# A change to a kernel

A Trainium2 kernel in raw Bass. Each change is traced through the code before it is run; then its result is given, and at the end why.

## The inputs

From the reference program:

~~~python
D_MODEL = 1024
BATCH = 1
SEQ = 1024
DEPTH = 1
DEC_BATCH = 8
DEC_SEQ = 8
PAST_LEN = 4096
PAGE_SIZE = 128
POOL_WINDOWS = (2, 4, 8, 16)
POOL_GROUPS = len(POOL_WINDOWS)
POOL_GROUP_DIM = D_MODEL // 8
POOL_DIM = POOL_GROUPS * POOL_GROUP_DIM
POOL_STATE = max(POOL_WINDOWS) - 1
N_HEADS = 8
QK_NOPE = 64
QK_ROPE = 32
QK_HEAD = QK_NOPE + QK_ROPE
V_HEAD = 64
Q_LORA = 384
KV_LORA = 256
ATTN_DIM = N_HEADS * V_HEAD
ROPE_THETA = 10000.0
SCALE = QK_HEAD ** -0.5
Q_BLOCK = 128
NEG = -1e30
N_BRANCH = 2
OFF_KV = Q_LORA
OFF_KR = OFF_KV + KV_LORA
OFF_POOL = OFF_KR + QK_ROPE
OFF_GATE = OFF_POOL + POOL_DIM
IN_COLS = OFF_GATE + N_BRANCH * D_MODEL
PEER_HEADS = 8
PEER_NKEYS = 128
PEER_EXPERTS = PEER_NKEYS * PEER_NKEYS
PEER_QDIM = 256
PEER_HALF = PEER_QDIM // 2
PEER_TOPK = 16
PEER_BLOCK = 128
EPS = 1e-6
kernel_name = 'pool_mla_peer_hybrid_step'
~~~

The reference program's inputs, by name, type and shape:

~~~text
x_prompt: float32 [1, 1024, 1024]
x_sample: float32 [8, 8, 1024]
cache_ckv: float32 [1, 320, 128, 256]
cache_krope: float32 [1, 320, 128, 32]
state_pool: float32 [1, 8, 15, 512]
page_table: int32 [8, 32]
norm1_w: float32 [1, 1024]
w_in: float32 [1, 1024, 3232]
q_lat_norm_w: float32 [1, 384]
w_q_up: float32 [1, 384, 8, 96]
kv_lat_norm_w: float32 [1, 256]
w_uk: float32 [1, 256, 8, 64]
w_uv: float32 [1, 256, 8, 64]
q_norm_w: float32 [1, 96]
k_norm_w: float32 [1, 96]
w_attn_br: float32 [1, 512, 1024]
pool_lin_w: float32 [1, 4, 128, 128]
pool_scale: float32 [1, 512]
w_pool_br: float32 [1, 512, 1024]
w_out: float32 [1, 1024, 1024]
norm2_w: float32 [1, 1024]
peer_w_q: float32 [1, 1024, 2048]
peer_keys: float32 [1, 8, 2, 128, 128]
peer_u: float32 [1, 16384, 1024]
peer_v: float32 [1, 16384, 1024]
~~~

## The kernel

This version passes the check below. Parts that the changes do not touch are left out, as marked.

~~~python
from contextlib import ExitStack
import concourse.bass as bass
from concourse import mybir
F32 = mybir.dt.float32
U32 = mybir.dt.uint32
I32 = mybir.dt.int32
ALU = mybir.AluOpType
ACT = mybir.ActivationFunctionType
AX = mybir.AxisListType.X
ds = bass.ds
D, SEQ, DB, DQ = 1024, 1024, 8, 8
P = 128
KD = D // P
NS = DB * DQ
TOK = SEQ + NS
PT = SEQ // P
H, DN, DR, DH = 8, 64, 32, 96
QL, KL = 384, 256
G, STATE = 4, 15
PAD = 16
# ... lines 21 to 34 left out
DIAGS = 3
# ... lines 36 to 42 stand in the diff
        self.tensor = tensor
    def at(self, word, parts, *dims):
        n = 1
        for d in dims:
            n *= d
        v = self.tensor[0:parts, word:word + n]
        if len(dims) == 2:
            return v.rearrange("p (a b) -> p a b", a=dims[0])
        if len(dims) == 3:
            return v.rearrange("p (a b c) -> p a b c", a=dims[0], b=dims[1])
        return v
# ... lines 54 to 62 left out
TOP = 52400 + (16384 - SCRATCH) // 4
# ... lines 64 to 70 left out
def build(nc, I, O):
    with ExitStack() as ctx:
        ar = Arena(ctx.enter_context(nc.sbuf_tensor("arena", [P, TOP], F32)))
# ... lines 74 to 78 left out
        env = dict(nc=nc, I=I, O=O, ar=ar, C=C, const=const, ids=ar.at(LATE, P, N_IDS).bitcast(U32), gates=ar.at(LATE + N_IDS, P, N_IDS))
        for name, shape in (("new_rows", [NS, KL + DR]), ("s_dram", [ROUTES, P, 2 * NK]), ("h_dram", [TOK, D]), ("xn2_dram", [TOK, D]),
                            ("xns_dram", [P, KD, NS]), ("zls_dram", [P, G, NS]), ("qls_dram", [P, 2, H * NS]), ("qrs_dram", [DR, H * NS]),
                            ("kn_dram", [H * DN, SEQ]), ("kr_dram", [H * DR, SEQ]), ("vv_dram", [SEQ, H * DN])):
            env[name] = nc.dram_tensor(name, shape, F32, kind="Internal").ap()
        sem = lambda n: ctx.enter_context(nc.semaphore(n))
        ps = ctx.enter_context(nc.psum_tensor("ps", [P, 8, 512], F32))
# ... lines 86 to 88 left out
        for i, tiles in enumerate(GROUPS_OF):
# ... lines 90 to 94 left out
        pg = Pages(env, ex.end, sem, ps, base + 8)
        sm = Sample(env, pg.end, ex.end, sem, ps, pg, pr)
        assert sm.end <= HALO, (sm.end, HALO)
        assert sm.last_store() <= route_slot(PT * H)
        block = ctx.enter_context(nc.Block())
        after = groups[1:] + [None]
        @block.sync
        def _(sp):
            pr.sync(Now(sp), groups[0], groups[1])
# ... lines 104 to 110 stand in the diff
        def _(pool):
            main = Main("POOL", pool, ex.pool(pool))
            pg.clear(main, pr)
            main.finish()
        @block.scalar
        def _(act):
            pr.scalar(Now(act), groups[0])
# ... lines 118 to 124 stand in the diff
        def _(pe):
            pr.tensor(Now(pe), groups[0])
# ... lines 127 to 133 stand in the diff
        def _(dve):
            pr.vector(Now(dve), groups[0])
# ... lines 136 to 142 stand in the diff
    if unit >= PT * H:
# ... lines 144 to 148 left out
def paced(i, tile, tiles, base):
# ... lines 150 to 152 left out
    while True:
        g = Group(i, tile, tiles, base, rate)
        latest = route_slot(unit + 4)
        if g.last:
            latest = min(latest, route_slot(PT * H) - SAMPLE_SLOTS - (DB * GROUPS + 1) * PAGE_SLOTS - 10)
# ... lines 158 to 163 left out
        self.name, self.eng, self.program, self.at = name, eng, program, 0
    def to(self, slot):
        while self.at < slot:
            next(self.program)
            self.at += 1
        return self.eng
# ... lines 170 to 175 left out
    def to(self, slot):
        return self.eng
# ... lines 178 to 187 left out
    def at(self, name, part=0.0):
        if self.base is None:
            return 0
        return int(self.begin[name] + part * (self.end[name] - self.begin[name]))
    def after(self, name, more=0):
# ... lines 193 to 204 left out
        self.T, self.first, self.last = tiles * P, i == 0, tile0 + tiles == PT
# ... lines 206 to 254 left out
        self.at, self.after = p.at, p.after
# ... lines 256 to 259 left out
class Prompt:
    def __init__(self, env, r0, extra, sem, ps, rt, ex, groups):
        self.nc, self.I, self.O, self.C, self.env, self.ps, self.rt, self.ex, self.groups = (
            env["nc"], env["I"], env["O"], env["C"], env, ps, rt, ex, groups)
        self.ar, self.r0 = env["ar"], r0
# ... lines 265 to 267 left out
        def take(*dims):
            nonlocal w
            n = 1
            for d in dims:
                n *= d
            w += n
            return self.ar.at(w - n, P, *dims)
        self.wukT, self.qlat0, self.qrope0 = take(H, KL), take(2, H * NS), take(H * NS)
        self.us, self.uspart = take(G, DB * (STATE + DQ)), [take(DB, STATE + DQ) for _ in range(2)]
        self.rows, self.zls = take(KL + DR), take(G, NS)
# ... lines 278 to 280 left out
        (self.consts_in, self.units_in, self.x_in, self.tabs_in, self.state_in, self.ukT_in) = (
            sem("a_" + n) for n in ("consts_in", "units_in", "x_in", "tabs_in", "state_in", "ukT_in"))
        self.w_in = [sem(f"a_w_in{s}") for s in range(3)]
# ... lines 284 to 288 left out
        (self.v_done, self.v_out, self.z_done, self.lin_done, self.zl_done, self.sample_done, self.sample_out) = (
            sem("b_" + n) for n in ("v", "v_out", "z", "lin", "zl", "sample", "sample_out"))
# ... lines 291 to 295 left out
        self.gate_done, self.branch_done, self.sig_done, self.mix_done = (sem("e_" + n) for n in ("gate", "branch", "sig", "mix"))
        self.wout_in, self.res_in = [sem(f"f_wout_in{s}") for s in range(3)], sem("f_res_in")
# ... lines 298 to 302 left out
        rt.first = [self.buf(11264 + 256 * q, 2, NK) for q in range(4)]
# ... lines 304 to 311 left out
    def xnT(self, g):
# ... lines 313 to 343 left out
    def part(self, s):
# ... lines 345 to 357 left out
    def attnT(self, g):
# ... lines 359 to 367 left out
    def sig(self, g, s):
        return self.buf(16960 + 768 * s, 2, g.T)
    def prod(self, g, d):
        return self.buf(6144 + (512 * (d % 2) if g.first else 0), 2, g.T)
    def mixed(self, g):
        return self.buf(12288, KD, g.T)
    def w_out(self, g, k):
# ... lines 375 to 406 left out
    def sync(self, main, g, following):
        if g.first:
            self.begin(main, g)
        self.load_weights(main, g)
        self.keep(main, g)
        self.load_keys(main, g)
        self.load_merge(main, g)
        if g.first:
            self.keep_first(main, g, following)
            return
        self.keep_rows(main, g)
        if following is not None:
            self.begin(main, following)
        self.keep_scores(main, g)
    def begin(self, main, g):
        sp = main.to(0 if g.first else self.groups[g.i - 1].at("s1"))
        I, cols = self.I, self.cols(g)
        if g.first:
            sp.dma_start(self.xnT(g)[:, :, 0:g.T], I["xT"][:, :, cols]).then_inc(self.x_in, 16)
            sp.dma_start(self.xnT(g)[:, :, g.T:], I["xT"][:, :, SEQ:SEQ + NS]).then_inc(self.x_in, 16)
# ... lines 427 to 442 left out
    def load_item(self, sp, g, j):
        I = self.I
        src = (I["w_front"][j] if j < 11 else I["w_uk"] if j == 11 else I["w_uv"] if j == 12 else I["w_qu"][j - 13] if j < 17 else I["pool_lin"])
# ... lines 446 to 455 left out
        sp = main.to(g.after("k3"))
        sp.wait_ge(self.up_done, 10 * g.i + 4)
        self.load_item(sp, g, 14)
    def keep(self, main, g):
        O, T = self.O, g.T
        sp = main.to(g.after("k3"))
# ... lines 462 to 473 left out
        sp = main.to(g.after(f"v{g.tiles - 1}"))
# ... lines 475 to 489 left out
        sp = main.to(g.after("q5"))
# ... lines 491 to 501 left out
        sp = main.to(g.after("lin3", 1))
# ... lines 503 to 532 left out
        I, last = self.I, len(g.units) - 1
# ... lines 534 to 558 left out
        I, last = self.I, len(g.units) - 1
# ... lines 560 to 562 left out
        sp = main.to(g.after(f"a{last - 2}"))
        sp.wait_ge(self.s_done, g.unit0 + last + 1)
        sp.dma_start(self.m_ring(0), I["w_merge"][0]).then_inc(self.m_in[0], 16)
        sp = main.to(g.after("a_end"))
# ... lines 567 to 574 left out
        sp = main.to(g.after("branch6"))
# ... lines 576 to 578 left out
        sp = main.to(g.after("gate7"))
# ... lines 580 to 582 left out
        sp = main.to(g.after("branch7"))
# ... lines 584 to 588 left out
        env = self.env
# ... lines 590 to 602 left out
        sp = main.to(g.at("s0"))
# ... lines 604 to 606 left out
    def store_scores(self, sp, g, x):
        by_unit = self.env["s_dram"][0:PT * 8].rearrange("(t u) p c -> t u p c", u=8)
        j, lo, hi = g.steps[2 * x]
        i, m = j // 2 % 4, j // 8
        sp.wait_ge(self.k_out, g.sets0 + 2 * x + 2)
        for q in range(4):
            dst = by_unit[g.tile0 + lo:g.tile0 + hi, 4 * m + q, 32 * i:32 * i + 32, :].rearrange("t p c -> p t c")
            src = self.score_rows(g, x % 2)[32 * q:32 * q + 32, 0:hi - lo]
            sp.dma_start(dst, src.rearrange("p t s k -> p t (s k)")).then_inc(self.stored[x % 2], 16)
    def keep_first(self, main, g, following):
        sp, env = main.to(0), self.env
# ... lines 618 to 647 left out
        sp = main.to(g.after("s_end", 1))
        for b in range(2):
            sp.wait_ge(self.stored[b], 16 * (g.stores0 + 16))
    def tensor(self, main, g):
        if g.first:
            self.gates = self.early_gates(main.to(0), g)
        self.pe_project(main, g)
        self.pe_heads(main, g)
        self.pe_attention(main, g)
        self.pe_merge(main, g)
        self.pe_out(main, g)
        self.pe_scores(main, g)
    def early_gates(self, pe, g):
        xnT = self.xnT(g)
# ... lines 662 to 682 left out
    def pe_project(self, main, g):
        t, ps, i, N = self.nc.tensor, self.ps, g.i, g.N
        xnT = self.xnT(g)
# ... lines 686 to 695 left out
        for j in range(11):
# ... lines 697 to 711 left out
            bank = ps[:, 2 + j % 2 if j < 9 else j - 3, 0:N]
# ... lines 713 to 757 left out
        t, ps, i, N, T = self.nc.tensor, self.ps, g.i, g.N, g.T
# ... lines 759 to 843 left out
        t, ps, i = self.nc.tensor, self.ps, g.i
# ... lines 845 to 933 left out
        t, ps, i, T = self.nc.tensor, self.ps, g.i, g.T
        xnT, attnT, zl = self.xnT(g), self.attnT(g), self.zl(g)
# ... lines 936 to 956 left out
        t, ps = self.nc.tensor, self.ps
# ... lines 958 to 962 left out
        t, ps, mixed = self.nc.tensor, self.ps, self.mixed(g)
# ... lines 964 to 979 left out
        t, ps, i, mixed = self.nc.tensor, self.ps, g.i, self.mixed(g)
# ... lines 981 to 998 left out
        t, ps = self.nc.tensor, self.ps
# ... lines 1000 to 1010 left out
        for e, (j, lo, hi) in enumerate(g.steps):
# ... lines 1012 to 1033 left out
    def scalar(self, main, g):
        self.act_project(main, g)
        self.act_heads(main, g)
        self.act_attention(main, g)
        self.act_merge(main, g)
        self.act_out(main, g)
        self.act_scores(main, g)
    def act_project(self, main, g):
        s, ps, i, N = self.nc.scalar, self.ps, g.i, g.N
        xnT, sq, qlat, cT, uP = self.xnT(g), self.sq(g), self.qlat(g), self.cT(g), self.uP(g)
# ... lines 1044 to 1046 left out
        for half in range(2):
# ... lines 1048 to 1084 left out
        s, ps, i, N, T = self.nc.scalar, self.ps, g.i, g.N, g.T
        sq, raw = self.sq(g), self.raw(g)
        def square(act, u, src, rows=P):
# ... lines 1088 to 1145 left out
    def act_attention(self, main, g):
        s, ps, i = self.nc.scalar, self.ps, g.i
# ... lines 1148 to 1179 left out
        for q in range(g.tiles):
            act = main.to(g.after(f"at{q}"))
            act.wait_ge(self.at_done, g.tile0 + q + 1)
            s.activation(self.attnT(g)[:, :, q * P:(q + 1) * P], ps[:, 2 + q % 2, :].rearrange("p (k t) -> p k t", k=4), ACT.Copy,
                         scale=0.5).then_inc(self.at_out, 1)
    def early_tanh(self, act, g, d):
        act.wait_ge(self.gate_done, d + 1)
        self.nc.scalar.activation(self.early_sig(d), self.ps[:, d % 2, :].rearrange("p (a t) -> p a t", a=2), ACT.Tanh, scale=0.5).then_inc(self.sig_done, 1)
# ... lines 1188 to 1191 left out
        s, ps, i, T = self.nc.scalar, self.ps, g.i, g.T
# ... lines 1193 to 1220 left out
        s, ps = self.nc.scalar, self.ps
        for e, (j, lo, hi) in enumerate(g.steps):
# ... lines 1223 to 1236 left out
    def copy_scores(self, act, g, e):
        s, (j, lo, hi), x = self.nc.scalar, g.steps[e], e // 2
        act.wait_ge(self.k_done, e + 1)
        src = self.ps[:, self.key_bank(g, e), lo * P:hi * P]
# ... lines 1241 to 1251 left out
    def vector(self, main, g):
        self.dve_project(main, g)
        self.dve_heads(main, g)
        self.dve_attention(main, g)
        self.dve_merge(main, g)
        self.dve_out(main, g)
        self.dve_scores(main, g)
# ... lines 1259 to 1265 left out
    def dve_project(self, main, g):
        v, ps, i, N = self.nc.vector, self.ps, g.i, g.N
        xnT, qlat, cT = self.xnT(g), self.qlat(g), self.cT(g)
# ... lines 1269 to 1307 left out
    def dve_heads(self, main, g):
        v, ps, i, N = self.nc.vector, self.ps, g.i, g.N
# ... lines 1310 to 1315 left out
        for s in range(6):
            dve, bank = main.to(g.after(f"sk{s}")), ps[:, 6 + s % 2, 0:N]
# ... lines 1318 to 1330 left out
        for s in range(6):
            dve, bank = main.to(g.after(f"sq{s}")), ps[:, 6 + s % 2, 0:N]
# ... lines 1333 to 1346 left out
    def windows(self, main, g):
# ... lines 1348 to 1360 left out
        for c in range(G):
            dve = main.to(g.at(f"q{c}"))
            src, ssrc = uP[:, c, 0:PAD + T], us4[c]
            for lv in range(c + 1):
                lo, sh = (2 << lv) - 1, 1 << lv
# ... lines 1366 to 1371 left out
                src, ssrc = dst, sdst
# ... lines 1373 to 1379 left out
            lo = 2 * PAD if g.first else PAD
# ... lines 1381 to 1384 left out
        v, ps, st, n = self.nc.vector, self.ps, self.stats(), len(g.units)
# ... lines 1386 to 1414 left out
    def dve_merge(self, main, g):
        v, ps, i, T = self.nc.vector, self.ps, g.i, g.T
        mixed = self.mixed(g)
        for d in range(KD):
            prod = self.prod(g, d)
# ... lines 1420 to 1422 left out
            sig, B = (self.early_sig(d), self.branch_bank(d)) if g.first else (self.sig(g, d % 2), 6)
# ... lines 1424 to 1449 left out
        v, ps = self.nc.vector, self.ps
# ... lines 1451 to 1458 left out
        for e, (j, lo, hi) in enumerate(g.steps):
# ... lines 1460 to 1470 left out
class Route:
    def __init__(self, env, sem):
        self.nc, self.C, self.ids, self.gates, ar = env["nc"], env["C"], env["ids"], env["gates"], env["ar"]
        w = ROUTE_AT
        def take(*dims):
            nonlocal w
            n = 1
            for d in dims:
                n *= d
            w += n
            return ar.at(w - n, P, *dims)
# ... lines 1482 to 1486 left out
        self.negb, self.sm = take(1), take(1)
# ... lines 1488 to 1552 left out
class Experts:
    XBUF = 5
    def __init__(self, env, sem, ps, rt):
        self.nc, self.I, self.O, self.C, self.env, self.rt, ar = env["nc"], env["I"], env["O"], env["C"], env, rt, env["ar"]
        self.ids, self.gates = env["ids"], env["gates"]
        w = XREP
        def take(*dims):
            nonlocal w
            n = 1
            for d in dims:
                n *= d
            w += n
            return ar.at(w - n, P, *dims)
# ... lines 1566 to 1582 left out
        self.v_count, at, self.tile_counts = [], [0] * 4, []
# ... lines 1584 to 1630 left out
    def sync(self, sp):
        for k in range(SLOTS):
            if k in LOAD_AT:
                self.rt.load(sp, LOAD_AT[k])
            t, r = divmod(k, 128)
            if r == 80 and t < PT:
                rows = P if t + 1 < PT else NS
                need(sp, self.stored, 16 * t)
                sp.dma_start(self.rows[0:rows], self.env["xn2_dram"][(t + 1) * P:(t + 1) * P + rows, :]).then_inc(self.xt_in, 16)
            t, r = divmod(k - LAG, 128)
            if 0 <= t <= PT and r == (112 if t < PT else 40):
                rows = P if t < PT else NS
                sp.wait_ge(self.x_set, min(4 * t + 4, 4 * PT - 2))
                need(sp, self.stored, 16 * t)
                sp.dma_start(self.rows[0:rows, :], self.env["h_dram"][t * P:t * P + rows, :]).then_inc(self.h_in, 16)
            if 1 <= t <= PT and r == 10:
                self.store(sp, t - 1)
            yield
        self.store(sp, PT)
        sp.wait_ge(self.stored, 16 * (PT + 1))
# ... lines 1651 to 1656 left out
    def tensor(self, pe):
        for k in range(SLOTS):
            q = k - LAG
            if q >= 0 and (q + 1) % self.width(q) == 0:
                t, r, w = q // 128, q % 128, self.width(q)
                q0 = q - w + 1
                last = r == (127 if t < PT else 63)
                pe.wait_ge(self.diag_done, q // 16 + 1)
                if r == w - 1:
                    need(pe, self.collected, t)
                for j in range(w):
                    pe.wait_ge(self.v_in[(q0 + j) % VRING], 16 * ((q0 + j) // VRING + 1))
                for n in range(2):
                    for j in range(w):
                        mm = self.nc.tensor.matmul(self.acc[32 * j:32 * j + 32, n, :], self.diag[:, (q0 + j) // 16 % DIAGS, (q0 + j) % 16, :],
                                                   self.v_ring[:, (q0 + j) % VRING, n * 512:(n + 1) * 512], start=r == w - 1, stop=last)
                        if n:
                            mm.then_inc(self.v_used[j], 1)
            yield
# ... lines 1676 to 1684 left out
    def scalar(self, act):
        for k in range(SLOTS):
            if k in EXPERTS_AT:
                self.rt.softmax(act, EXPERTS_AT[k])
            if k < NU:
                u, s = divmod(k, TOPK)
                if s == 15:
                    act.wait_ge(self.act_in, u + 1)
                    self.nc.scalar.activation(self.th, self.th, ACT.Tanh, scale=0.7978845608028654 * GELU_CUBE).then_inc(self.tanh_done, 1)
            u, s = divmod(k, TOPK)
            if s == 2 and 1 <= u <= NU // 16:
                self.diagonals(act, u - 1)
            t = (k + 24) // 128
            if 1 <= t <= PT:
                for j, ahead in enumerate((24, 12, 8, 4)):
                    if k == 128 * t - ahead and j < (4 if t < PT else 2):
                        self.replicate(act, 4 * t + j)
            yield
# ... lines 1703 to 1724 left out
    def weights(self, dve, c):
# ... lines 1726 to 1729 left out
        v.scalar_tensor_tensor(out=self.wt[:, c % 2, :], in0=self.th, scalar=1.0, in1=self.a2, op0=ALU.add, op1=ALU.mult).then_inc(self.weights_done, 1)
    def diagonals(self, act, c):
# ... lines 1732 to 1734 left out
        if c >= DIAGS:
            q = 16 * (c - DIAGS) + 16
            w0 = self.width(q - 16)
            for j in range(w0):
                act.wait_ge(self.v_used[j], self.v_count[q - w0 + j])
# ... lines 1740 to 1743 left out
    def collect(self, dve, t):
# ... lines 1745 to 1749 left out
        self.nc.vector.tensor_tensor(h, h, self.acc[0:rows].rearrange("p a b -> p (a b)"), ALU.add).then_inc(self.collected, 1)
    def vector(self, dve):
        rt = self.rt
        for k in range(SLOTS):
            u, s = divmod(k, TOPK)
            if k < NU:
                self.dot(dve, k)
                if s == 15:
                    self.gelu_in(u)
            if s == 1 and 1 <= u <= NU // 16:
                self.weights(dve, u - 1)
            if k in EIGHT_AT:
                rt.top_eight(dve, EIGHT_AT[k])
            if k in SIXTEEN_AT:
                rt.top_sixteen()
            if k in PAIRS_AT:
                rt.pairs()
            if k in EXPERTS_AT:
                rt.experts(dve, EXPERTS_AT[k])
            t, r = divmod(k - LAG, 128)
            if 1 <= t <= PT and r == 2:
                self.collect(dve, t - 1)
            yield
        self.collect(dve, PT)
class Pages:
    PPB = NPAGES + 1
    def __init__(self, env, w, sem, ps, first):
        self.nc, self.I, self.C, self.env, self.first, ar = env["nc"], env["I"], env["C"], env, first, env["ar"]
        def take(parts, *dims):
            nonlocal w
            n = 1
            for d in dims:
                n *= d
            w += n
            return ar.at(w - n, parts, *dims)
# ... lines 1785 to 1809 left out
    def group(self, gi):
        b, g = divmod(gi, GROUPS)
# ... lines 1812 to 1828 left out
    def load_group(self, sp, gi):
        par = gi % 3
        need(sp, self.pv_done, gi - 2)
# ... lines 1832 to 1838 stand in the diff
        for gi in range(3):
            self.load_group(sp, gi)
        for gi in range(1, DB * GROUPS):
            b, g, par, n, at, slot = self.group(gi)
            sp = main.to(slot + PAGE_SLOTS + 1)
            if gi + 2 < DB * GROUPS:
# ... lines 1845 to 1850 stand in the diff
        for b in range(2):
# ... lines 1852 to 1863 left out
    def transposes(self, pe, j, at, par):
        t, src = self.nc.tensor, self.source(j, par)
        need(pe, self.t_out, at + j)
        for k in range(2):
            last = t.transpose(self.tp[:, k * P:(k + 1) * P], src[:, 1 + k * P:1 + (k + 1) * P], self.C["ident"])
        if j == 1:
            last = t.transpose(self.tp[:, KL:KL + P], self.ropes, self.C["ident"])
        elif j == GP:
            last = t.transpose(self.tp[0:DR, KL:KL + P], src[:, KL + 1:PGW], self.C["ident"])
        last.then_inc(self.t_done, 1)
    def keys(self, pe, j, n, at, gi, b):
# ... lines 1875 to 1890 left out
        elif j == GP:
# ... lines 1892 to 1909 left out
    def result(self, pe, b):
        need(pe, self.latT_out, b)
        pe.wait_ge(self.lat_done, b + 1)
# ... lines 1913 to 1919 stand in the diff
            b, g, par, n, at, slot = self.group(gi)
            pe = main.to(slot)
            if gi < last:
                self.group_arrived(pe, gi, b, n, par)
                self.transposes(pe, 0, at, par)
            if gi >= 2:
                self.weigh(pe, self.group(gi - 2)[3], gi - 2, (gi - 2) % 3)
            for j in range(5):
                if j == 3:
                    pe = main.to(slot + 4)
                    if 1 <= gi <= last:
                        self.spread_maxima(pe, gi - 1)
                    if b and g == 1:
                        self.result(pe, b - 1)
                pe = main.to(slot + KEY_AT[j])
                if 1 <= gi <= last and j == 1:
                    self.maxima(pe, gi - 1)
                if gi < last and j < n:
# ... lines 1938 to 1943 stand in the diff
        need(act, self.s_done, at + j - 1)
        wide = KL + P if j == 1 else KL
        last = s.activation(self.cTp[:, j % 2, 0:wide], self.tp[:, 0:wide], ACT.Copy)
# ... lines 1947 to 1949 left out
        elif j == GP:
# ... lines 1951 to 1963 left out
    def root(self, act, n, gi):
        act.wait_ge(self.norm_in, gi + 1)
        self.nc.scalar.activation(self.rk[:, 0:n, :], self.rk[:, 0:n, :], ACT.Sqrt, bias=self.C["eps"], scale=1.0 / DH).then_inc(self.norm_root, 1)
    def correct(self, act, gi):
        act.wait_ge(self.m_done, gi + 1)
        self.nc.scalar.activation(self.corr, self.m[(gi + 1) % 2], ACT.Exp, bias=self.m[gi % 2], scale=-1.0).then_inc(self.corr_done, 1)
# ... lines 1970 to 1973 left out
    def copy_result(self, act, b):
        act.wait_ge(self.latT_done, b + 1)
        for k in range(2):
# ... lines 1977 to 1983 stand in the diff
            act = main.to(slot)
            if gi < last:
                self.copy_page(act, 0, at, par)
            if 1 <= gi <= last:
                self.root(act, self.group(gi - 1)[3], gi - 1)
            for j in range(5):
                act = main.to(slot + KEY_AT[j])
                if gi < last and j < n and j + 1 < n:
                    self.copy_page(act, j + 1, at, par)
                if b and g == 1 and j == 3:
                    self.copy_result(act, b - 1)
                if 1 <= gi <= last and j == 4:
                    self.correct(act, gi - 1)
                    self.exponentials(act, self.group(gi - 1)[3], gi - 1)
                if gi < last and j < n:
# ... lines 1999 to 2004 stand in the diff
        v.memset(self.acc, 0.0)
        v.drain()
    def key_norm(self, dve, j, at):
        dve.wait_ge(self.ksq_done, at + j + 1)
        self.nc.vector.tensor_reduce(out=self.ssn[:, j, :], in_=self.sqp[:, j % 2, :].rearrange("p (h d) -> p h d", h=H), axis=AX,
                                     op=ALU.add).then_inc(self.ks_done, 1)
    def norm_sum(self, dve, n, gi):
        v = self.nc.vector
        dve.wait_ge(self.kr_sq, gi + 1)
        v.tensor_reduce(out=self.sskr[:, 0:n], in_=self.krsq[:, 0:n, :], axis=AX, op=ALU.add)
        v.drain()
        v.tensor_tensor(self.rk[:, 0:n, :], self.ssn[:, 0:n, :], self.sskr[:, 0:n].unsqueeze(2).to_broadcast([P, n, H]),
                        ALU.add).then_inc(self.norm_in, 1)
    def scale(self, dve, n, at, gi):
# ... lines 2019 to 2025 left out
        v.tensor_tensor(sc[:, 0:n, :].rearrange("p a (h q) -> p (a h) q", h=H),
                        self.small_ps[gi % 2][:, 0:n * NS].rearrange("p (a q) -> p a q", q=DQ), rkb, ALU.mult).then_inc(self.scaled, 1)
# ... lines 2028 to 2032 left out
    def new_maximum(self, dve, gi):
# ... lines 2034 to 2036 left out
        v.tensor_tensor_reduce(out=self.held, in0=self.maxT[gi % 2], in1=self.C["ones"][0:NS, :], scale=1.0, scalar=self.m[gi % 2],
                               op0=ALU.mult, op1=ALU.max, accum_out=mnew)
        v.drain()
        v.tensor_scalar(self.diag, self.C["ident"][0:NS, 0:NS], mnew, None, ALU.mult)
# ... lines 2041 to 2045 left out
    def accumulate(self, dve, gi):
# ... lines 2047 to 2049 left out
        v.scalar_tensor_tensor(out=self.acc, in0=self.acc, scalar=self.corr, in1=self.acc_ps[0:NS, 0:KL + 1], op0=ALU.mult,
                               op1=ALU.add).then_inc(self.acc_out, 1)
        v.drain()
    def divide(self, dve, b, following):
# ... lines 2054 to 2057 left out
        v.tensor_scalar(self.lat, self.acc[:, 1:KL + 1], self.rl, None, ALU.mult).then_inc(self.lat_done, 1)
# ... lines 2059 to 2065 stand in the diff
        for gi in range(last + 2):
            b, g, par, n, at, slot = self.group(gi)
            dve = main.to(slot + 1)
            if 1 <= gi <= last:
                self.scale(dve, self.group(gi - 1)[3], self.group(gi - 1)[4], gi - 1)
            if gi >= 2:
                self.accumulate(dve, gi - 2)
                if self.group(gi - 2)[3] > GP:
                    self.divide(dve, self.group(gi - 2)[0], gi - 1)
            for j in range(5):
                if 1 <= gi <= last and j == 3:
                    self.subtract(main.to(slot + 5), self.group(gi - 1)[3], gi - 1)
                dve = main.to(slot + KEY_AT[j] + 1)
                if 1 <= gi <= last and j == 1:
                    self.new_maximum(dve, gi - 1)
                if gi < last and j < n:
# ... lines 2082 to 2087 stand in the diff
        def take(*dims):
            nonlocal w
            n = 1
            for d in dims:
                n *= d
            w += n
            return ar.at(w - n, P, *dims)
        first = w
# ... lines 2096 to 2109 stand in the diff
        self.latT = pg.latT
        self.AT = pg.group(DB * GROUPS + 1)[5] + 6
        self.ps = ps
        self.uv_in, self.x_in = sem("s_uv_in"), sem("s_x_in")
        self.res_in, self.p_in, self.wout_in = pr.res_in, pr.p_in, pr.wout_in[0]
# ... lines 2115 to 2117 left out
        self.gate_done, self.branch_done, self.sig_done, self.mix_done, self.w_in = pr.gate_done, pr.branch_done, pr.sig_done, pr.mix_done, pr.m_in
        self.q_done, self.q_out, self.k_done, self.k_out = pr.q_done, pr.q_out, pr.k_done, pr.k_out
# ... lines 2120 to 2156 stand in the diff
                    sp.dma_start(self.pring[s], self.I["w_peer"][2 * h + 2 + s]).then_inc(self.p_in[s], 16)
            sp.wait_ge(self.k_out, self.s0 + h + 1)
            i, m = h % 4, h // 4
            for j in range(2):
                sp.dma_start(env["s_dram"][PT * 8 + 2 * m + j, 32 * i:32 * i + 32, :], self.out[32 * j:32 * j + 32, h % 2, :]).then_inc(self.stored[h % 2], 16)
        sp.wait_ge(self.rows_stored, self.rows0 + 32)
        for b in range(2):
            sp.wait_ge(self.stored[b], self.stored0 + H // 2 * 32)
    def tensor(self, main):
        t, ps = self.nc.tensor, self.ps
        pe = main.to(self.AT + 1)
        pe.wait_ge(self.uv_in, 16)
        pe.wait_ge(self.pg.latT_out, DB)
        for h in range(H):
            o = (h % 2) * DN
            for k in range(2):
# ... lines 2173 to 2203 stand in the diff
        last.then_inc(self.t_done, 1)
# ... lines 2205 to 2218 stand in the diff
                t.matmul(ps[0:NS, 2 + h % 2, s * P:(s + 1) * P], self.qb[:, s, :], self.pring[s][:, 8, :], start=True, stop=True).then_inc(self.k_done, 1)
    def scalar(self, main):
        s, ps = self.nc.scalar, self.ps
# ... lines 2222 to 2269 stand in the diff
            v.tensor_copy(self.out[0:NS, h % 2, :], ps[0:NS, 2 + h % 2, 0:2 * P]).then_inc(self.k_out, 1)
_OUTS = {"y_prompt": (SEQ, D), "y_sample": (NS, D), "ckvT": (P, 2, TOK), "kropeT": (DR, TOK),
         "poolT": (P, G, STATE), "poolsT": (P, G, DB, STATE)}
def constants():
# ... lines 2274 to 2282 left out
    half = DR // 2
    pos = np.concatenate([np.arange(SEQ), 4096 + np.tile(np.arange(DQ), DB)]).astype(np.float32)
    freq = np.float32(10000.0) ** (-np.arange(half, dtype=np.float32) / np.float32(half))
# ... lines 2286 to 2292 left out
def kernel(**inp):
# ... lines 2294 to 2296 left out
    A = {k: np.asarray(v) for k, v in inp.items()}
# ... lines 2298 to 2327 left out
    arrays = {
# ... lines 2329 to 2335 left out
        "w_merge": merge_w, "w_out": chunked(A["w_out"][0]), "norm2": np.tile(A["norm2_w"], (P, 1)), "w_peer": peer_w,
# ... lines 2337 to 2355 left out
~~~

## The check

Each version is built for the chip and then run in the instruction-level simulator with its race detector on. The run must end, and the outputs must be finite and agree with the reference within bounds. A version can fail by a data race, a semaphore race, a deadlock, NaN or inf, wrong values, a read of memory that it has not written, or a refusal by the build. The simulator fills memory that was never written with NaN and refuses most reads of bytes that still belong to an earlier tile.

## Change 1, to the kernel above

~~~diff
--- before.py
+++ after.py
@@ -36,7 +36,8 @@
 LAG = 20
 SLOTS = NU + LAG
 PAGE_SLOTS = 7
-SAMPLE_SLOTS = 6 + 20 + 4 * KD + 4 * H
+SAMPLE_SLOTS = 6 + 20 + 10 + 4 * H
+EARLY = 46
 KEY_AT = (1, 2, 3, 5, 6)
 class Arena:
     def __init__(self, tensor):
@@ -104,7 +105,7 @@
             main = Main("SP", sp, ex.sync(sp))
             for g, following in zip(groups[1:], after[1:]):
                 pr.sync(main, g, following)
-            pg.sync(main)
+            pg.sync(main, sm)
             sm.sync(main)
             main.finish()
         @block.gpsimd
@@ -118,7 +119,7 @@
             main = Main("ACT", act, ex.scalar(act))
             for g in groups[1:]:
                 pr.scalar(main, g)
-            pg.scalar(main)
+            pg.scalar(main, sm)
             sm.scalar(main)
             main.finish()
         @block.tensor
@@ -127,7 +128,7 @@
             main = Main("PE", pe, ex.tensor(pe))
             for g in groups[1:]:
                 pr.tensor(main, g)
-            pg.tensor(main)
+            pg.tensor(main, sm)
             sm.tensor(main)
             main.finish()
         @block.vector
@@ -136,7 +137,7 @@
             main = Main("DVE", dve, ex.vector(dve))
             for g in groups[1:]:
                 pr.vector(main, g)
-            pg.vector(main)
+            pg.vector(main, sm)
             sm.vector(main)
             main.finish()
 def found_at(unit):
@@ -1832,7 +1833,7 @@
         for j in range(GP):
             page = sp.value_load(self.table[0:1, gi * GP + j:gi * GP + j + 1], min_val=0, max_val=NPHYS - 1)
             sp.dma_start(self.pages[par][:, j, 1:PGW], self.I["cache"][ds(page, 1)].rearrange("a p c -> (a p) c")).then_inc(self.page_in[par], 16)
-    def sync(self, main):
+    def sync(self, main, sample):
         sp = main.to(self.first - 6)
         self.load_first(sp)
         self.load_new(sp, 0)
@@ -1845,6 +1846,7 @@
                 self.load_group(sp, gi + 2)
             if g == 0:
                 self.load_new(sp, b)
+            sample.load_early(sp, gi)
     def clear(self, main, prompt):
         g, pool = self.nc.gpsimd, main.to(self.first - 6)
         pool.wait_ge(prompt.k_out, steps_before(len(GROUPS_OF)))
@@ -1913,7 +1915,7 @@
         for k in range(2):
             last = self.nc.tensor.transpose(self.acc_ps[:, 320 + k * NS:320 + (k + 1) * NS], self.lat[:, k * P:(k + 1) * P], self.C["ident"][0:NS, 0:NS])
         last.then_inc(self.latT_done, 1)
-    def tensor(self, main):
+    def tensor(self, main, sample):
         main.to(self.first).wait_ge(self.loaded, 48 + 16 * GP)
         last = DB * GROUPS
         for gi in range(last + 2):
@@ -1938,6 +1940,7 @@
                     if j + 1 < n:
                         self.transposes(pe, j + 1, at, par)
                     self.keys(pe, j, n, at, gi, b)
+                sample.early_products(pe, gi, j)
     def copy_page(self, act, j, at, par):
         s = self.nc.scalar
         act.wait_ge(self.t_done, at + j + 1)
@@ -1977,7 +1980,7 @@
             dst = self.latT[:, k, :].rearrange("p (h t) -> p h t", h=H)[:, :, b * DQ:b * DQ + DQ]
             self.nc.scalar.activation(dst, self.acc_ps[:, 320 + k * NS:320 + (k + 1) * NS].rearrange("p (h q) -> p h q", h=H), ACT.Copy)
         self.nc.scalar.drain().then_inc(self.latT_out, 1)
-    def scalar(self, main):
+    def scalar(self, main, sample):
         last = DB * GROUPS
         for gi in range(last + 2):
             b, g, par, n, at, slot = self.group(gi)
@@ -1999,6 +2002,7 @@
                     self.square(act, j, at)
                     if j == n - 1:
                         self.square_rope(act, n, gi, par)
+            sample.early_tanh(act, gi)
     def start_batch(self, gi):
         v = self.nc.vector
         v.memset(self.m[gi % 2], NEG)
@@ -2059,7 +2063,7 @@
         if b + 1 < DB:
             v.drain()
             self.start_batch(following)
-    def vector(self, main):
+    def vector(self, main, sample):
         main.to(self.first)
         self.start_batch(0)
         last = DB * GROUPS
@@ -2082,6 +2086,8 @@
                     self.key_norm(dve, j, at)
                     if j == n - 1:
                         self.norm_sum(dve, n, gi)
+                if j == 0:
+                    sample.early_mix(dve, gi)
 class Sample:
     def __init__(self, env, w, over, sem, ps, pg, pr):
         self.nc, self.I, self.C, self.env, self.pg, ar = env["nc"], env["I"], env["C"], env, pg, env["ar"]
@@ -2096,14 +2102,15 @@
         lower = take(6, D)
         self.ring = [ar.at(first + s * 24 * P, P, 24, P) for s in range(2)]
         self.xnT, self.zls = take(KD, NS), take(G, NS)
-        self.mixed, self.sig, self.prod = take(KD, NS), take(2, 2 * NS), take(2, 2 * NS)
+        self.wattn = ar.at(first, P, KD * 4, P)
+        self.mixed, self.stage = take(KD, NS), take(2, KD * NS)
         self.attnT, self.st = take(4, NS), take(2)
         self.end = w
         w = over
         self.wuv, self.x, self.w2, self.xn = take(2, 512), take(D), take(D), take(D)
         upper = take(2, D)
         self.wout = [(lower[:, k, :] if k < 6 else upper[:, k - 6, :]) for k in range(KD)]
-        self.wout_parts = ((lower, 0, 6), (upper, 6, KD))
+        self.wout_parts = ((lower[:, 4:6, :], 4, 6), (upper, 6, KD), (lower[:, 0:4, :], 0, 4))
         self.pring = [take(9, P) for _ in range(2)]
         self.xn2T, self.qb, self.out = take(KD, NS), take(2, NS), take(2, 2 * NK)
         assert w <= pg.over, (w, pg.over)
@@ -2120,37 +2127,84 @@
         self.stored, self.rows_stored = pr.stored, pr.rows_stored
         self.res0, self.p0, self.wout0 = 16 * (PT + n), [peers_before(r, n) for r in range(2)], 32 * n
         self.m0, self.w0, self.s0, self.stored0, self.rows0 = KD * n, 64 * (n + 1), steps_before(n), 16 * stores_before(n), 32 * PT
+    def load_chunk(self, sp, d):
+        for lo, hi in ((0, 16), (20, 24)):
+            sp.dma_start(self.ring[d % 2][:, lo:hi, :], self.I["w_merge"][d][:, lo:hi, :]).then_inc(self.w_in[d % 2], 16)
+    def load_early(self, sp, gi):
+        if gi == EARLY - 3:
+            sp.dma_start(self.xnT, self.env["xns_dram"]).then_inc(self.x_in, 16)
+            sp.dma_start(self.zls, self.env["zls_dram"]).then_inc(self.x_in, 16)
+            for d in range(2):
+                self.load_chunk(sp, d)
+        d, half = divmod(gi - EARLY, 2)
+        if half and 0 <= d < KD:
+            sp.wait_ge(self.branch_done, self.m0 + d + 1)
+            if d + 2 < KD:
+                self.load_chunk(sp, d + 2)
+            elif d == KD - 1:
+                sp.dma_start(self.wattn.rearrange("p (d k) c -> p d (k c)", d=KD),
+                             self.I["w_merge"][:, :, 16:20, :].rearrange("d p k c -> p d (k c)")).then_inc(self.w_in[0], 16)
+    def load_out(self, sp, n):
+        part, lo, hi = self.wout_parts[n]
+        sp.dma_start(part, self.I["w_out"][:, lo:hi, :]).then_inc(self.wout_in, 16)
+    def early_products(self, pe, gi, j):
+        d, half = divmod(gi - EARLY, 2)
+        if not 0 <= d < KD:
+            return
+        t, ring, bank, s, x = self.nc.tensor, self.ring[d % 2], self.ps[:, 7, :], d % 2, 5 * half + j
+        if x == 0:
+            pe.wait_ge(self.w_in[s], self.w0 + 32 * (d // 2 + 1))
+            if d == 0:
+                pe.wait_ge(self.x_in, 32)
+            if d >= 2:
+                pe.wait_ge(self.mix_done, self.m0 + d - 1)
+        for m in (2 * x, 2 * x + 1):
+            a, k = divmod(m, KD)
+            if a < 2:
+                last = t.matmul(bank[:, (2 * s + a) * NS:(2 * s + a + 1) * NS], ring[:, m, :], self.xnT[:, k, :], start=k == 0, stop=k == KD - 1)
+            else:
+                last = t.matmul(bank[:, (4 + s) * NS:(5 + s) * NS], ring[:, 20 + k, :], self.zls[:, k, 0:NS], start=k == 0, stop=k == 3)
+        if x == 7:
+            last.then_inc(self.gate_done, 1)
+        if x == 9:
+            last.then_inc(self.branch_done, 1)
+    def early_tanh(self, act, gi):
+        d, half = divmod(gi - EARLY, 2)
+        if half and 0 <= d < KD:
+            act.wait_ge(self.gate_done, self.m0 + d + 1)
+            src = self.ps[:, 7, d % 2 * 2 * NS:(d % 2 + 1) * 2 * NS].rearrange("p (a t) -> p a t", a=2)
+            self.nc.scalar.activation(self.stage[:, :, d * NS:(d + 1) * NS], src, ACT.Tanh, scale=0.5).then_inc(self.sig_done, 1)
+    def early_mix(self, dve, gi):
+        d, half = divmod(gi - EARLY - 2, 2)
+        if not half and 0 <= d < KD:
+            dve.wait_ge(self.sig_done, self.m0 + d + 1)
+            dve.wait_ge(self.branch_done, self.m0 + d + 1)
+            pool = self.stage[:, 1, d * NS:(d + 1) * NS]
+            self.nc.vector.scalar_tensor_tensor(out=pool, in0=pool, scalar=1.0, in1=self.ps[:, 7, (4 + d % 2) * NS:(5 + d % 2) * NS],
+                                                op0=ALU.add, op1=ALU.mult).then_inc(self.mix_done, 1)
     def last_store(self):
-        return self.AT + 19 + 4 * KD + 4 * H + 1
+        return self.AT + 29 + 4 * H + 1
     def sync(self, main):
         env = self.env
-        sp = main.to(self.AT - 12)
-        sp.dma_start(self.xnT, env["xns_dram"]).then_inc(self.x_in, 16)
-        sp.dma_start(self.zls, env["zls_dram"]).then_inc(self.x_in, 16)
-        for s in range(2):
-            sp.dma_start(self.ring[s], self.I["w_merge"][s]).then_inc(self.w_in[s], 16)
         sp = main.to(self.AT)
         sp.wait_ge(self.pg.latT_out, DB)
         sp.dma_start(self.wuv, self.I["w_uv"]).then_inc(self.uv_in, 16)
         sp.dma_start(self.x[0:NS], self.I["x_tok"][SEQ:SEQ + NS, :]).then_inc(self.res_in, 16)
         sp.dma_start(self.w2, self.I["norm2"]).then_inc(self.res_in, 16)
+        for part in range(2):
+            self.load_out(sp, part)
         for s in range(2):
             sp.dma_start(self.pring[s], self.I["w_peer"][s]).then_inc(self.p_in[s], 16)
-        for d in range(2, KD):
-            sp = main.to(self.AT + 4 + 4 * (d - 1))
-            sp.wait_ge(self.branch_done, self.m0 + d - 1)
-            sp.dma_start(self.ring[d % 2], self.I["w_merge"][d]).then_inc(self.w_in[d % 2], 16)
-        sp = main.to(self.AT + 6 + 4 * KD - 4)
-        sp.wait_ge(self.branch_done, self.m0 + KD)
-        for part, lo, hi in self.wout_parts:
-            sp.dma_start(part, self.I["w_out"][:, lo:hi, :]).then_inc(self.wout_in, 16)
-        sp = main.to(self.AT + 6 + 4 * KD + 10)
+        sp = main.to(self.AT + 7)
+        sp.wait_ge(self.branch_done, self.m0 + KD + 1)
+        self.load_out(sp, 2)
+        sp = main.to(self.AT + 16 + 10)
         sp.wait_ge(self.h_out, 1)
         sp.dma_start(env["h_dram"][SEQ:SEQ + NS, :], self.x[0:NS]).then_inc(self.rows_stored, 16)
         sp.wait_ge(self.xn_done, 1)
         sp.dma_start(env["xn2_dram"][SEQ:SEQ + NS, :], self.xn[0:NS]).then_inc(self.rows_stored, 16)
         for h in range(H):
-            sp = main.to(self.AT + 19 + 4 * KD + 4 * h + 4)
+            sp = main.to(self.AT + 29 + 4 * h + 4)
             if h + 1 < H:
                 for s in range(2):
                     sp.wait_ge(self.k_done, self.s0 + 2 * h + s + 1)
@@ -2173,31 +2227,21 @@
                 last = t.matmul(ps[o:o + DN, 6, h // 2 * NS:(h // 2 + 1) * NS], self.wuv[:, k, h * DN:(h + 1) * DN], self.latT[:, k, h * NS:(h + 1) * NS],
                                 start=k == 0, stop=k == 1)
             last.then_inc(self.uv_done, 1)
+        pe = main.to(self.AT + 4)
         pe.wait_ge(self.at_out, 1)
-        pe.wait_ge(self.x_in, 32)
+        pe.wait_ge(self.w_in[0], self.w0 + 32 * (KD // 2) + 16)
         for d in range(KD):
-            pe = main.to(self.AT + 4 + 4 * d)
-            ring, bank, branch = self.ring[d % 2], ps[:, 6 + d % 2, :], ps[:, 2 + d % 2, :]
-            pe.wait_ge(self.w_in[d % 2], self.w0 + 16 * (d // 2 + 1))
-            if d >= 2:
-                pe.wait_ge(self.mix_done, self.m0 + d - 1)
-            for a in range(2):
-                for k in range(KD):
-                    last = t.matmul(bank[:, a * NS:(a + 1) * NS], ring[:, a * KD + k, :], self.xnT[:, k, :], start=k == 0, stop=k == KD - 1)
-            last.then_inc(self.gate_done, 1)
-            pe = main.to(self.AT + 4 + 4 * d + 2)
-            for a, src in enumerate((self.attnT, self.zls)):
-                for k in range(4):
-                    last = t.matmul(branch[:, a * NS:(a + 1) * NS], ring[:, 16 + 4 * a + k, :], src[:, k, 0:NS], start=k == 0, stop=k == 3)
-            last.then_inc(self.branch_done, 1)
-        pe = main.to(self.AT + 6 + 4 * KD)
-        pe.wait_ge(self.wout_in, self.wout0 + 32)
-        pe.wait_ge(self.mix_done, self.m0 + KD)
+            for k in range(4):
+                last = t.matmul(ps[:, 2, d * NS:(d + 1) * NS], self.wattn[:, 4 * d + k, :], self.attnT[:, k, 0:NS], start=k == 0, stop=k == 3)
+        last.then_inc(self.branch_done, 1)
+        pe = main.to(self.AT + 16)
+        pe.wait_ge(self.wout_in, self.wout0 + 48)
+        pe.wait_ge(self.mix_done, self.m0 + KD + 1)
         for c in range(2):
             for k in range(KD):
                 last = t.matmul(ps[0:NS, 2 + c, :], self.mixed[:, k, :], self.wout[k][:, c * 512:(c + 1) * 512], start=k == 0, stop=k == KD - 1)
         last.then_inc(self.h_done, 1)
-        pe = main.to(self.AT + 6 + 4 * KD + 11)
+        pe = main.to(self.AT + 16 + 11)
         pe.wait_ge(self.xn_done, 1)
         for k in range(KD):
             last = t.transpose(ps[:, 4, k * NS:(k + 1) * NS], self.xn[0:NS, k * P:(k + 1) * P], self.C["ident"][0:NS, 0:NS])
@@ -2205,14 +2249,14 @@
         pe.wait_ge(self.t_out, 1)
         for h in range(H):
             for s in range(2):
-                pe = main.to(self.AT + 19 + 4 * KD + 4 * h + 2 * s)
+                pe = main.to(self.AT + 29 + 4 * h + 2 * s)
                 pe.wait_ge(self.p_in[s], self.p0[s] + 16 * (h + 1))
                 if h:
                     pe.wait_ge(self.q_out, self.s0 + 2 * h + s - 1)
                 for k in range(KD):
                     last = t.matmul(ps[:, 6 + s, 0:NS], self.pring[s][:, k, :], self.xn2T[:, k, :], start=k == 0, stop=k == KD - 1)
                 last.then_inc(self.q_done, 1)
-                pe = main.to(self.AT + 19 + 4 * KD + 4 * h + 2 * s + 1)
+                pe = main.to(self.AT + 29 + 4 * h + 2 * s + 1)
                 pe.wait_ge(self.q_out, self.s0 + 2 * h + s + 1)
                 if h >= 2:
                     pe.wait_ge(self.k_out, self.s0 + h - 1)
@@ -2222,48 +2266,40 @@
         act = main.to(self.AT + 2)
         act.wait_ge(self.uv_done, H)
         s.activation(self.attnT, ps[:, 6, 0:4 * NS].rearrange("p (a b) -> p a b", a=4), ACT.Copy, scale=0.5).then_inc(self.at_out, 1)
-        for d in range(KD):
-            act = main.to(self.AT + 4 + 4 * d + 2)
-            act.wait_ge(self.gate_done, self.m0 + d + 1)
-            if d >= 2:
-                act.wait_ge(self.mix_done, self.m0 + d - 1)
-            s.activation(self.sig[:, d % 2, :], ps[:, 6 + d % 2, 0:2 * NS], ACT.Tanh, scale=0.5).then_inc(self.sig_done, 1)
-        act = main.to(self.AT + 6 + 4 * KD + 6)
+        act = main.to(self.AT + 16 + 6)
         act.wait_ge(self.h_out, 1)
         s.activation(self.xn[0:NS], self.x[0:NS], ACT.Square, accum_out=self.st[0:NS, 0:1])
         s.drain()
         s.activation(self.st[0:NS, 1:2], self.st[0:NS, 0:1], ACT.Sqrt, bias=self.C["eps"][0:NS], scale=1.0 / D).then_inc(self.std_done, 1)
-        act = main.to(self.AT + 6 + 4 * KD + 12)
+        act = main.to(self.AT + 16 + 12)
         act.wait_ge(self.t_done, 1)
         s.activation(self.xn2T.rearrange("p a b -> p (a b)"), ps[:, 4, :], ACT.Copy).then_inc(self.t_out, 1)
         for h in range(H):
             for i in range(2):
-                act = main.to(self.AT + 19 + 4 * KD + 4 * h + 2 * i + 1)
+                act = main.to(self.AT + 29 + 4 * h + 2 * i + 1)
                 act.wait_ge(self.q_done, self.s0 + 2 * h + i + 1)
                 if h:
                     act.wait_ge(self.k_done, self.s0 + 2 * h + i - 1)
                 s.activation(self.qb[:, i, :], ps[:, 6 + i, 0:NS], ACT.Copy).then_inc(self.q_out, 1)
     def vector(self, main):
         v, ps = self.nc.vector, self.ps
-        for d in range(KD):
-            dve = main.to(self.AT + 4 + 4 * d + 4)
-            dve.wait_ge(self.sig_done, self.m0 + d + 1)
-            dve.wait_ge(self.branch_done, self.m0 + d + 1)
-            v.scalar_tensor_tensor(out=self.prod[:, d % 2, :], in0=self.sig[:, d % 2, :], scalar=1.0, in1=ps[:, 2 + d % 2, 0:2 * NS], op0=ALU.add, op1=ALU.mult)
-            v.drain()
-            v.tensor_tensor(self.mixed[:, d, :], self.prod[:, d % 2, 0:NS], self.prod[:, d % 2, NS:2 * NS], ALU.add).then_inc(self.mix_done, 1)
-        dve = main.to(self.AT + 6 + 4 * KD + 5)
+        dve = main.to(self.AT + 8)
+        dve.wait_ge(self.branch_done, self.m0 + KD + 1)
+        v.scalar_tensor_tensor(out=self.stage[:, 0, :], in0=self.stage[:, 0, :], scalar=1.0, in1=ps[:, 2, :], op0=ALU.add, op1=ALU.mult)
+        v.drain()
+        v.tensor_tensor(self.mixed.rearrange("p a b -> p (a b)"), self.stage[:, 0, :], self.stage[:, 1, :], ALU.add).then_inc(self.mix_done, 1)
+        dve = main.to(self.AT + 16 + 5)
         dve.wait_ge(self.h_done, 1)
         dve.wait_ge(self.res_in, self.res0 + 32)
         x = self.x[0:NS]
         v.tensor_tensor(x, x, ps[0:NS, 2:4, :].rearrange("p a b -> p (a b)"), ALU.add).then_inc(self.h_out, 1)
-        dve = main.to(self.AT + 6 + 4 * KD + 8)
+        dve = main.to(self.AT + 16 + 8)
         dve.wait_ge(self.std_done, 1)
         v.reciprocal(self.st[0:NS, 1:2], self.st[0:NS, 1:2])
         v.drain()
         v.scalar_tensor_tensor(out=self.xn[0:NS], in0=x, scalar=self.st[0:NS, 1:2], in1=self.w2[0:NS], op0=ALU.mult, op1=ALU.mult).then_inc(self.xn_done, 1)
         for h in range(H):
-            dve = main.to(self.AT + 19 + 4 * KD + 4 * h + 4)
+            dve = main.to(self.AT + 29 + 4 * h + 4)
             dve.wait_ge(self.k_done, self.s0 + 2 * h + 2)
             if h >= 2:
                 dve.wait_ge(self.stored[h % 2], self.stored0 + 32 * (h // 2))
~~~

### Trace

1. Hunks in order.
- Constants: `SAMPLE_SLOTS` goes from 90 to 68; `EARLY = 46` is new.
- The four engine blocks hand `sm` to `Pages`.
- `Pages.sync` calls `load_early` per group, `tensor` calls `early_products` per `j`, `scalar` calls `early_tanh` per group, and `vector` calls `early_mix` at `j == 0`.
- `Sample.__init__`: `wattn` overlays the ring, `stage` replaces `sig` and `prod`, and `wout_parts` has three parts.
- New Sample methods touch bank 7, `ring`, `xnT`, `zls`, `stage`, `w_in`, `x_in`, `gate_done`, `branch_done`, `sig_done` and `mix_done`.
- The late Sample keeps one attention product in bank 2 and one mix; slot offsets shrink.

2. Slots. `last_store` was AT+84 and is now AT+62. `SAMPLE_SLOTS` falls by the same 22, so the reservation stays 6 above `last_store`. The late steps run AT+4 (product), AT+7 (load), AT+8 (mix), AT+16 (output) and AT+29 (scores), with offsets inside the last two kept.

3. Do all chunks fit the group loop? GROUPS is left out; 32 past pages in groups of GP with `j` up to 4 suggest GP = 4 and 8 groups per batch, so `last` = 64. Chunk d uses gi = 46+2d and 47+2d: 46/47, 52/53 for d = 3, 60/61 for d = 7. The mix of d runs at 48+2d, ending at 62. SP covers 1..63, the others 0..65. Negative d returns early. Every chunk runs.

4. Product indices. x = 5*half+j runs 0..9 and m runs 0..19. m 0..7 is a = 0, 8..15 is a = 1, 16..19 is a = 2 with k 0..3 reading `ring[:, 20 + k, :]`. `load_chunk` fills 0:16 and 20:24, exactly those. `gate_done` at x = 7 closes m = 15, and `branch_done` at x = 9 closes m = 19.

5. Accumulation in bank 7. Does `start=k == 0` spoil an open sum, since it clears bits over the whole bank? The three groups of a chunk follow one another on PE, and chunk d+1 starts after x = 9 of d. No bank 7 sum among the printed lines is open when another starts, and finished data are not erased.

6. Load counts. Each chunk adds 32 to `w_in[d % 2]`. For d = 0 PE wants w0+32, for d = 4 w0+96, for d = 6 w0+128. Chunk d+2 is issued after `branch_done` m0+d+1, so only one chunk per semaphore is in flight. `wattn` adds 16 after chunk 6, and PE waits `32 * (KD // 2) + 16` = 144. These agree.

7. Overlays. The ring is 6144 words; `wattn` is 8*4*128 = 4096 words from the same start. It loads after `branch_done` m0+8, when PE has finished both rings. `lower[:, 4:6, :]` is words 4096..6143, apart from `wattn`. `lower[:, 0:4, :]` loads after m0+9, the attention product's own increment. `upper` loads at AT behind `sp.wait_ge(self.pg.latT_out, DB)`, as `wuv` and `pring` do. `wout_in` collects 3*16 and PE waits +48.

8. The `wattn` transfer: destination [128, 8, 512], source `d p k c -> p d (k c)` with k and c contiguous inside 16:20, so the same shape. Row index 4*d+k matches `self.wattn[:, 4 * d + k, :]`.

9. The late mix. `stage[:, 0]` holds all eight tanh blocks; `early_mix` for d = 7 already made DVE wait for `sig_done` m0+8. It multiplies bank 2, where column block d is chunk d's attention branch. `v.drain()` stands before the add into `mixed`. Each mix has one PSUM input. `mix_done` reaches m0+9, as PE asks. Values are the old formula, split.

10. Space: `mixed`+`sig`+`prod` was 1024 words, `mixed`+`stage` is 1536, growth 2 KiB. HALO is left out, so `sm.end <= HALO` cannot be summed.

11. Deadlock? `early_tanh` at gi = 47 waits for a gate from PE at `j == 2` of that group. SP waits for the branch after issuing `load_group(sp, gi + 2)`. `early_mix` of d waits for work of the previous group. PE for chunk d waits `mix_done` m0+d-1, the mix of d-2, placed two groups earlier. No cycle appears.

12. Same-byte reuse of bank 7: chunk d+2 reuses columns `2 * s * NS` and `4 + s` only after mix d, which follows tanh d. Byte for byte this is ordered.

13. What about the bank as a unit? The Trainium skill's PSUM page says two engines on one bank and quadrant at once collide even at disjoint columns, and that guarding is per bank. All bank 7 work spans 128 partitions, so all four quadrants. For d = 0, PE increments `gate_done` at x = 7 (gi 47, j = 2), then writes columns 256..319 at x = 8 and 9. ACT waits only `act.wait_ge(self.gate_done, self.m0 + d + 1)` and reads columns 0..127. PE waits for nothing of ACT's tanh before x = 8 or 9. ACT's queue position after its `j` loop is not an order against PE's later matmuls unless a left-out wait supplies one.

14. The DVE side. At gi = 48 `early_mix` for d = 0 reads bank 7 columns 256..319 after `branch_done` m0+1. In that same group PE runs chunk 1, x = 0..4, writing columns 128..255. Chunk 1 has no mix wait, because `if d >= 2` excludes it. For d = 4, PE waits mix_done m0+3 (mixes 0..2), while mix 3 is due in the same group, 54. So PE writes bank 7 while DVE may read it, in every pair of chunks. ACT's tanh of d also has no printed order against chunk d+1's first matmuls. The removed code had kept parities in banks `6 + d % 2` and branches in `2 + d % 2`, which this merge undoes.

15. Does Pages itself use bank 7? Its PSUM views are left out, so nothing is concluded there.

16. Weighing: indices, counts, overlays and values all close. The fault on the printed lines is bank 7 shared by PE writes with ACT and DVE reads, with no bank-wide wait, first possible at gi 47 between x = 8/9 and `early_tanh`, then at gi 48 with `early_mix`. The bytes are disjoint, so a purely byte-based detector would let it through; that is the main doubt. The forecast is a PSUM bank conflict reported as a race.

Verdict before the run: it fails with a data race (chance of passing: 46 in 100).

### Result

The version failed with a data race.

~~~text
PsumBankConflict: PSUM bank conflict (core 0): Activation READ(ps) and the earlier PE WRITE(ps) both use PSUM bank 7, partitions 0-31, and nothing orders them: the earlier instruction is PE instruction #5716 and engine Activation is only synchronized with PE instructions through #5711.
Prior Instruction I-27648 :  PE Matmult out=[dt.float32@ps_set+3840:[[4096, 128], [1, 64]]] in=[dt.float32@arena_set+48331:[[55472, 128], [1, 64]], dt.float32@arena_set+44427:[[55472, 128], [1, 128]]] start_tensor_calc=False stop_tensor_calc=True tile_size=(128, 128) tile_position=(0, 0)  update:S[e_branch]++1
Current Instruction I-17835 : ACT Activation wait:S[e_gate]>=25 out=[dt.float32@arena_set+48907:[[55472, 128], [512, 2], [1, 64]]] in=[dt.float32@ps_set+3584:[[4096, 128], [1, 128]], 0, 0.5, 0] func=ActivationFunctionType.Tanh  update:S[e_sig]++1
~~~

## Trying a fix

Steps 13 and 14 found this: with `m0` 24, ACT's tanh waits `e_gate` >= 25, and ACT is synchronized with PE only through #5711, while #5716 raises `e_branch`. The repair must make PE, ACT and DVE take turns on bank 7, including mix against the next chunk.

~~~diff
--- before.py
+++ after.py
@@ -2077,4 +2077,5 @@
                 if self.group(gi - 2)[3] > GP:
                     self.divide(dve, self.group(gi - 2)[0], gi - 1)
+            sample.early_mix(dve, gi)
             for j in range(5):
                 if 1 <= gi <= last and j == 3:
@@ -2087,6 +2088,4 @@
                     if j == n - 1:
                         self.norm_sum(dve, n, gi)
-                if j == 0:
-                    sample.early_mix(dve, gi)
 class Sample:
     def __init__(self, env, w, over, sem, ps, pg, pr):
@@ -2157,6 +2156,6 @@
             if d == 0:
                 pe.wait_ge(self.x_in, 32)
-            if d >= 2:
-                pe.wait_ge(self.mix_done, self.m0 + d - 1)
+            if d >= 1:
+                pe.wait_ge(self.mix_done, self.m0 + d)
         for m in (2 * x, 2 * x + 1):
             a, k = divmod(m, KD)
@@ -2172,5 +2171,5 @@
         d, half = divmod(gi - EARLY, 2)
         if half and 0 <= d < KD:
-            act.wait_ge(self.gate_done, self.m0 + d + 1)
+            act.wait_ge(self.branch_done, self.m0 + d + 1)
             src = self.ps[:, 7, d % 2 * 2 * NS:(d % 2 + 1) * 2 * NS].rearrange("p (a t) -> p a t", a=2)
             self.nc.scalar.activation(self.stage[:, :, d * NS:(d + 1) * NS], src, ACT.Tanh, scale=0.5).then_inc(self.sig_done, 1)
~~~

Tanh d follows every matmul of chunk d, mix d follows tanh d, and chunk d+1 starts after mix d, so bank 7 changes hands in one chain. The new waits could deadlock; moving the mix before DVE's `j` loop puts it at `slot + 1`, the same slot as PE's wait, and it needs only the previous group's products. What remains is a left-out user of bank 7 or of the enlarged `stage` memory. A pass is more likely than not. Chance of passing: 80 in 100.

The patched version passed the check.

The run confirms that the message is gone and no second fault shows; the patched version was not run on a chip. The patch cures the fault, giving up the tanh's overlap with the last branch matmuls and the mix's overlap with the next chunk. Moving `early_mix` was not tested alone. The forecast's "it needs only the previous group's products" is false: `dve.wait_ge(self.sig_done, self.m0 + d + 1)` also needs ACT's tanh, and the chunk's products span two groups. The message does not name #5711 as the matmul that raises `e_gate`: PE's work for pages 3 and 4 stands between that matmul and the x = 9 matmuls, so an earlier wait of ACT's may be what reaches #5711.

## Why change 1 failed

The rule that decides the case is in the message, which names bank and partitions, and in the Trainium skill's PSUM page, which measures a collision per bank and quadrant even at disjoint columns. On a chip, if the two accesses overlap in time, the pair raises `PSUM_COLLISION` and the read can return wrong data.

Before the change, gates stood in `6 + d % 2` and branches in `2 + d % 2`, with reuse after `mix_done`.

The trace in hindsight. The trace's verdict was right. Step 13 decided it and named the kind of pair reported, a branch matmul against the first tanh; the message shows only the last one, m = 19 at x = 9, and does not report x = 8. Step 14's remark that the tanh of d has no printed order against chunk d+1's first matmuls is doubtful: before x = 0 of that chunk PE runs `self.transposes(pe, j + 1, at, par)`, whose `need(pe, self.t_out, at + j)` appears to wait for an ACT page copy that stands after that tanh in ACT's program; the increment of `t_out` is on a left-out line.

Step 14's race of `early_mix` with the next chunk follows from the printed waits (`if d >= 2` with `self.m0 + d - 1`), but no run reported it; the patched version orders it. The result settles step 16's doubt: for two engines in PSUM the checker works per bank and 32-partition quadrant, not per byte.

Step 3 guessed GP and GROUPS. Step 10 (HALO) and step 15 (the Pages views) rested on left-out lines. The failing version was built and run, so `assert sm.end <= HALO` held and step 10's open point is settled. Step 15's was not settled by the failure; the patched version passed with bank 7 still in use, so the check met no conflict there.

To carry over. When a change gathers several products into one PSUM bank, check that each access by a second engine is ordered, before or after, against every matmul that writes the same bank and 32-partition quadrant, and that any two other engines using it are ordered in the same way; disjoint columns give no protection.
